# A change to a kernel

A Trainium2 kernel in Tile. Each change is traced through the code before it is run; then its result is given, and at the end why.

## The inputs

From the reference program:

~~~python
D_MODEL = 1024
BATCH = 1
SEQ = 512
DEPTH = 2
CHUNK = 64
N_META = 16
N_HEADS_A = 8
HEAD_DIM = 64
D_A = N_HEADS_A * HEAD_DIM
N_IDX_HEADS = 8
IDX_DIM = HEAD_DIM
TOPK_MAX = 256
POOL_WINDOWS = (2, 4, 8, 16)
N_POOL_GROUPS = len(POOL_WINDOWS)
D_B = D_MODEL // 2
POOL_GROUP_DIM = D_B // N_POOL_GROUPS
Q_BLOCK = 128
ROPE_THETA = 10000.0
EPS = 1e-6
NEG_INF = -1e30
IN_WIDTHS = (D_A, HEAD_DIM, HEAD_DIM, D_A, D_B, D_B, N_IDX_HEADS * IDX_DIM, IDX_DIM, N_IDX_HEADS, 2 * D_MODEL)
D_IN = sum(IN_WIDTHS)
kernel_name = 'hybrid_dsa_pool_gated_block'
_drawn_inputs = setup_inputs
def setup_inputs(seed: int = 0) -> dict:
    key = jax.random.key(seed)
    ks = jax.random.split(key, 12)
    def nrm(k, shape, scale):
        return scale * jax.random.normal(k, shape, jnp.float32)
    return {
        'x': nrm(ks[0], (BATCH, SEQ, D_MODEL), 1.0),
        'meta_tokens': nrm(ks[1], (N_META, D_MODEL), 1.0),
        'norm_gain': 1.0 + nrm(ks[2], (DEPTH, D_MODEL), 0.05),
        'w_in': nrm(ks[3], (DEPTH, D_MODEL, D_IN), D_MODEL ** -0.5),
        'q_norm_gain': 1.0 + nrm(ks[4], (DEPTH, HEAD_DIM), 0.05),
        'k_norm_gain': 1.0 + nrm(ks[5], (DEPTH, HEAD_DIM), 0.05),
        'pool_w': nrm(ks[6], (DEPTH, N_POOL_GROUPS, POOL_GROUP_DIM, POOL_GROUP_DIM), POOL_GROUP_DIM ** -0.5),
        'pool_b': nrm(ks[7], (DEPTH, D_B), 0.02),
        'pool_scale': 1.0 + nrm(ks[8], (DEPTH, D_B), 0.1),
        'w_branch_a': nrm(ks[9], (DEPTH, D_A, D_MODEL), D_A ** -0.5),
        'w_branch_b': nrm(ks[10], (DEPTH, D_B, D_MODEL), D_B ** -0.5),
        'w_out': nrm(ks[11], (DEPTH, D_MODEL, D_MODEL), D_MODEL ** -0.5),
    }
def setup_inputs(seed=0):
    import zlib
    import numpy as np
    out = dict(_drawn_inputs(seed))
    spreads = {}
    factors = {'q_norm_gain': 8.0, 'k_norm_gain': 8.0, 'pool_b': 6.016}
    for name, (base, spread) in spreads.items():
        noise = np.random.default_rng([zlib.crc32(name.encode()), seed]).standard_normal(out[name].shape)
        drawn = base * np.exp(spread * noise) if base else spread * noise
        out[name] = jnp.asarray(drawn.astype(out[name].dtype))
    for name, factor in factors.items():
        out[name] = (out[name] * factor).astype(out[name].dtype)
    return out
~~~

## The kernel

This version passes the check below. Parts that the changes do not touch are left out, as marked.

~~~python
from collections import deque
from contextlib import ExitStack, nullcontext
import concourse.bass as bass
import concourse.tile as tile
from concourse import mybir
from concourse._compat import with_exitstack
F32 = mybir.dt.float32
F32R = mybir.dt.float32r
AF = mybir.ActivationFunctionType
OP = mybir.AluOpType
AX = mybir.AxisListType
D = 1024
KT = D // 128
T = 528
NM = 16
NH = 8
HD = 64
EPS = 1e-6
BIG = 1e30
TAKEN = -3e38
IDX_SCALE = (NH ** -0.5) * (HD ** -0.5)
TOK = [(0, 16), (16, 128), (144, 128), (272, 128), (400, 128)]
HB = 272
NCOL = 968
LB = 6
PB = 4
R_ATT = ((1.4, 2.2), (1.6, 1.6))
FULL = 1.05
CAP = 1.5
SHARE = 0.8
W0 = 19
LAG0 = 2
LAG1 = 2
LAG2 = 3
LAG3 = 3
FI = 6
QN = 2
R_IDX = 3
UF = 2
QI = 3
LEAD = 5
NK = [144, 272, 400, 528]
KPARTS = [[(0, 144)], [(0, 272)], [(0, 400)], [(0, 272), (272, 256)]]
KV = 200
class Metered:
    def __init__(self, engine, cost):
        self.engine, self.cost, self.us = engine, cost, 0.0
    def __getattr__(self, name):
        fn = getattr(self.engine, name)
        def call(*a, **k):
            self.us += self.cost(name, *a)
            return fn(*a, **k)
        return call
def cols(ap):
    n = 1
    for d in ap.shape[1:]:
        n *= d
    return n
def pe_cost(name, out, a, b):
    if name == "transpose":
        return 0.082 if a.dtype == F32R else 0.107
    n = cols(b)
    if a.dtype == F32R:
        return max(n / 2167, 0.107)
    return 4 * n / 2400 / (2 if out.shape[0] <= 64 else 1)
def dve_cost(name, out, a=None, *rest):
    if name == "memset":
        return 0.08
    n = max(cols(out), cols(a))
    each = 0.00052 if name in ("tensor_copy", "tensor_scalar") else 0.00104
    return {"match_replace": 0.13, "tensor_tensor_reduce": 0.18}.get(name, 0.07) + n * each
@with_exitstack
def tile_block(ctx: ExitStack, tc: tile.TileContext, x, meta, w_in, pool_w, w_a, w_b, w_out, rows, hgain, c_tab, out):
# ... lines 74 to 76 left out
    one = ctx.enter_context(tc.tile_pool(name="one", bufs=1))
    wpool = ctx.enter_context(tc.tile_pool(name="wpool", bufs=2))
    tmp = ctx.enter_context(tc.tile_pool(name="tmp", bufs=2))
    psum = ctx.enter_context(tc.tile_pool(name="psum", bufs=4, space=bass.MemoryType.PSUM))
    ctx.enter_context(tc.manual_schedule(engines={mybir.EngineType.PE, mybir.EngineType.DVE}))
    def f(ap):
        return ap.bitcast(F32)
    BANKS = {"d": 3, "a": 4, "v": 1}
    def bank(tag, dt=F32):
        return psum.tile([128, 512], dt, tag=tag, name=tag, bufs=BANKS[tag])
    def w_rows(w, c0, cols):
        return w.rearrange("(k p) e -> p k e", p=128)[:, :, c0:c0 + cols]
# ... lines 89 to 91 left out
    for l in range(2):
        wi = w_rows(w_in[l], 0, w_in.shape[2])
        chunks.append([(wi[:, :, 2176:2432], 0)])
        plain.add(len(chunks))
        chunks.append([(wi[:, :, 512:640], 0), (wi[:, :, 2688:2816], 128)])
        mb = [3784, 4040, 4296, 4552]
# ... lines 98 to 105 left out
    W = {"load": 0, "prep": 0, "use": 0}
    raws, ready = {}, {}
    def w_place():
        c = W["load"]
        W["load"] += 1
        kt = chunks[c][0][0].shape[1]
        shape = [128, 2, 4, 128] if c in mixed else [128, kt // 2, 2048 // kt]
        raws[c] = [wpool.tile(shape, F32, tag="raw", name="raw", bufs=4) for s in range(2)]
        return c
    def w_fetch(c, s):
        kt = chunks[c][0][0].shape[1]
        if c in mixed:
            src = chunks[c][0][0]
            for eh in range(2):
                nc.sync.dma_start(raws[c][s][:, eh], src[:, 4 * s:4 * s + 4, eh * 128:eh * 128 + 128])
            return
        for src, o in chunks[c]:
            nc.sync.dma_start(raws[c][s][:, :, o:o + src.shape[2]], src[:, s * kt // 2:(s + 1) * kt // 2, :])
    def w_load():
        if W["load"] < len(chunks):
            c = w_place()
            for s in range(2):
                w_fetch(c, s)
# ... lines 129 to 132 left out
    def prep_one():
        popped[0] += 1
        prep_q.popleft()()
    def w_tile():
        return wpool.tile([128, 1024], F32R, tag="w", name="w", bufs=8)
    def w_prep_enqueue(casts_first=False, after=None):
        c = W["prep"]
        if c >= len(chunks):
            return
        W["prep"] += 1
        kt = chunks[c][0][0].shape[1]
        cols = 2048 // kt
        if c in plain:
            return
        ready[c] = {}
        if c in mixed:
            prep_q.extend(mixed_prep(c))
            return
        parts = ready[c] = ([], [])
        def split(which):
            t = w_tile().rearrange("p (k e) -> p k e", e=cols)
            parts[which].extend(t[:, k] for k in range(kt // 2))
            return t
        his = {}
        def high(s):
            his[s] = split(0)
            act.copy(his[s], raws[c][s])
        def low(s):
            dve.tensor_sub(split(1), raws[c][s], f(his[s]))
            if s == 1:
                del raws[c]
                w_load()
        def second():
            low(0)
            high(1)
        def minus(s):
            t = split(1)
            act.activation(t, raws[c][s], AF.Copy, scale=-1.0)
            gp.dma_start(t, raws[c][s], accum_op=OP.add)
        def plus(s):
            t = split(0)
            act.copy(t, raws[c][s])
            if s == 1:
                del raws[c]
                w_load()
                with tc.issue_after(added[0]):
                    first_sum(c + 1)
        def highs():
            with tc.issue_after(after) if after else nullcontext():
                high(0)
                high(1)
        if casts_first:
            prep_q.extend((highs, lambda: low(0), lambda: low(1)))
        elif c in by_dma:
            prep_q.extend((lambda: minus(0), lambda: minus(1), lambda: plus(0)))
            if c in metas:
                prep_q.append(lambda: meta_queries(metas[c], raws[c]))
            prep_q.append(lambda: plus(1))
        else:
            prep_q.extend((lambda: high(0), second, lambda: low(1)))
    added = [None]
    def first_sum(c):
        if c in mixed:
            gp.dma_start(raws[c][0][:, 1], raws[c][0][:, 0], accum_op=OP.add)
    def mixed_prep(c):
        r0, r1 = raws[c]
        blk = {"a11": r0[:, 0], "a21": r0[:, 1], "a12": r1[:, 0], "a22": r1[:, 1]}
        src = {"a11": "a11", "a12": "a12", "a22": "a22", "s3": "a21", "s2": "s2", "s1": "a11", "s4": "a12"}
        ops = ready[c]
        def hi(n):
            t = w_tile().rearrange("p (s k e) -> p s k e", s=2, k=4)
            ops[n] = t
            act.copy(t[:, 0], blk[src[n]])
        def lo(n):
            dve.tensor_sub(ops[n][:, 1], blk[src[n]], f(ops[n][:, 0]))
        def i0():
            hi("a12")
        def i1():
            lo("a12")
            blk["s2"] = tmp.tile([128, 544], F32, tag="L", name="s2", bufs=LB)[:, :512].rearrange(
                "p (k e) -> p k e", k=4)
            dve.tensor_add(blk["s2"], blk["a21"], blk["a22"])
            gp.dma_start(blk["a12"], blk["s2"], accum_op=OP.add)
            hi("a11")
        def i2():
            lo("a11")
            dve.tensor_sub(blk["a11"], blk["s2"], blk["a11"])
        def i3():
            hi("s2")
        def i4():
            lo("s2")
            hi("s1")
        def i5():
            lo("s1")
            hi("s3")
        def i6():
            lo("s3")
            hi("s4")
            first_sum(c + 1)
        def i7():
            lo("s4")
            hi("a22")
        def i8():
            lo("a22")
            del raws[c]
            w_load()
        def counted(fn):
            def item():
                fn()
                progress[c] += 1
            return item
        progress[c] = 0
        return [counted(fn) for fn in (i0, i1, i2, i3, i4, i5, i6, i7, i8)]
    def flush_prep():
        while prep_q:
            prep_one()
    def chunk(ahead=True):
        flush_prep()
        c = W["use"]
        W["use"] += 1
        if ahead:
            w_prep_enqueue()
        return ready.pop(c)
# ... lines 256 to 258 left out
    rate = [1]
    def later(fn, n=2):
        pend.append((count[0] + n, fn))
    def pump(n=1):
        for _ in range(n):
            while fill:
                try:
                    next(fill[0])
                    break
                except StopIteration:
                    fill.popleft()
# ... lines 270 to 272 left out
    def half_done():
        credit[0] += rate[0] / 2
        n = int(credit[0])
        credit[0] -= n
        pump(n)
    def group_done():
        count[0] += 1
        due = [p for p in pend if p[0] <= count[0]]
        for p in due:
            pend.remove(p)
        for p in due:
            p[1]()
        if prep_q and hold[0]:
            hold[0] -= 1
            prep_one()
        half_done()
        spare[0] += share[0] * (pe.us - seen[0]) - (dve.us - seen[1])
        spare[0] = min(spare[0], CAP)
        seen[0], seen[1] = pe.us, dve.us
        while spare[0] > 0 and sel:
            before = dve.us
            try:
                next(sel[0])
            except StopIteration:
                sel.popleft()
            spare[0] -= dve.us - before
        seen[1] = dve.us
    def flush():
        while pend:
            pend.popleft()[1]()
    def drain():
        while fill:
            pump()
    consts = one.tile([128, NCOL], F32, name="consts")
    par = one.tile([32, 128], F32, name="par")
    start = one.tile([128, 2, D], F32, tag="D", name="start")
    junk, mt = start[:, 0, :], start[:16, 1, :]
    dma = nc.sync.dma_start
    xt = one.tile([128, 4, D], F32, tag="C", name="xt")
# ... lines 312 to 316 left out
    warm = one.tile([128, 1], F32, name="warm")
    ones = one.tile([128, 1], F32, name="ones")
    dve.memset(ones, 1.0)
    act.activation(warm, ones, AF.Exp)
    idle = tmp.tile([128, 544], F32R, tag="L", name="idle", bufs=LB)
    dve.memset(f(idle[:, :256]), 0.0)
    dve.tensor_copy(idle[:, :256], f(idle[:, :256]))
    def spin(n):
        ps = bank("d")
        for _ in range(n):
            pe.matmul(ps[:, :256], idle[:, :128], idle[:, :256], start=True, stop=True)
    spin(W0)
    gains = one.tile([128, 2, 2, 64], F32, name="gains")
# ... lines 330 to 344 left out
    identr = one.tile([128, 128], F32R, name="identr")
    act.copy(identr, ident)
    mhalf = one.tile([128, 1], F32, name="mhalf")
    dve.memset(mhalf, -0.5)
    parT = one.tile([128, 32], F32, name="parT")
    fold = one.tile([128, 32], F32, name="fold")
    psc = one.tile([128, 8], F32, name="psc")
    RES = [one.tile([128, KT, T], F32, tag="R", name="res")]
    dram = ctx.enter_context(tc.tile_pool(name="dram", bufs=1, space=bass.MemoryType.DRAM))
    KK = one.tile([128, 2, T], F32R, name="KK")
    KI = {}
    V = one.tile([128, 4, 64], F32, name="V")
    VM = one.tile([16, 64], F32, name="VM")
    wab = one.tile([128, 4, NH], F32, name="wab")
    wsg = one.tile([128, 4, NH], F32, name="wsg")
    Cg = one.tile([128, 5, 64], F32, name="Cg")
    Sg = one.tile([128, 5, 64], F32, name="Sg")
    BV = one.tile([128, 4, 2, 64], F32, name="BV")
    RQ = one.tile([128, 4, NH], F32, name="RQ")
    qm = one.tile([128, NH, 16], F32R, name="qm")
    NR = one.tile([128, 4, NH], F32, name="NR")
    def small(n, name):
        return tmp.tile([128, n], F32, tag=f"sm{n}", name=name, bufs=6)
    def sheet(n, name):
        if n > HB:
            return tmp.tile([128, 544], F32, tag="L", name=name, bufs=LB)
        return tmp.tile([128, HB], F32, tag="tt", name=name, bufs=6)
    def tables(l, keys):
        if keys:
            gk = tmp.tile([128, 64], F32, tag="gk", name="gk", bufs=1)
            gp.tensor_scalar(gk, gains[:, 1, l], -0.125, None, op0=OP.mult)
        g = gk if keys else gains[:, 0, l]
        def bc(g):
            return g[:, None, :].to_broadcast([128, 5, 64])
        def sw(g):
            return g.rearrange("p (a d) -> p a d", a=2)[:, None, ::-1, :].to_broadcast([128, 5, 2, 32])
        s4 = stab.rearrange("p t (a d) -> p t a d", a=2)
        gp.tensor_tensor(Cg, ctab, bc(g), op=OP.mult)
        gp.tensor_tensor(Sg.rearrange("p t (a d) -> p t a d", a=2), s4, sw(g), op=OP.mult)
    def inv_rms(o, i, eng=gp, more=None):
        half = mhalf[:o.shape[0], :1].to_broadcast(list(o.shape))
        if more is not None:
            eng.tensor_scalar(o, i, more, EPS, op0=OP.add, op1=OP.add)
        elif i is not None:
            eng.tensor_scalar(o, i, EPS, None, op0=OP.add)
        return gp.tensor_tensor(o, o, half, op=OP.pow).ins
    hhi = one.tile([128, KT, T], F32R, name="hhi")
    hlo = one.tile([128, KT, T], F32R, name="hlo")
    H = hhi, hlo
    NF = [None]
    NM = []
    def norm_half(l, hf, rstd, lag=1, pool=(1, 3, 5, 7), warm_up=False):
        a, n = (0, HB) if hf == 0 else (HB, T - HB)
        rb = bank("a")
        for t in ((0, 1, 2) if hf == 0 else (3, 4)):
            s, m = TOK[t]
            if warm_up and t == 2:
                spin(3)
            pe.transpose(rb[:, s - a:s - a + m], rstd[:m, t:t + 1].to_broadcast([m, 128]), ident[:m, :m])
        if warm_up:
            spin(5)
        if hf == 0:
            NF[0] = [one.tile([128, 4, T], F32, tag=tag, name="nf") for tag in ("Ahi", "Alo")]
        nf = [NF[0][k // 4][:, k % 4, a:a + n] for k in range(KT)]
        for k in range(KT + lag):
            if k < KT:
                t = nf[k]
                dve.scalar_tensor_tensor(t, RES[0][:, k, a:a + n], parT[:, l * 8 + k:l * 8 + k + 1], rb[:, :n],
                                         op0=OP.mult, op1=OP.mult)
                end = act.copy(hhi[:, k, a:a + n], t)
            if k >= lag:
                j = k - lag
                (gp if j in pool else dve).tensor_sub(hlo[:, j, a:a + n], nf[j], f(hhi[:, j, a:a + n]))
        return end.ins
    def by_columns(ps, n, passes):
        for p, (h, w) in enumerate(passes):
            for k in range(KT):
                j = slice(32 * (k % 4), 32 * (k % 4) + 32)
                pe.matmul(ps[j, :n], h(k), w(k), start=p == 0 and k < 4, stop=p == len(passes) - 1 and k >= 4,
                          skip_group_check=True)
    def meta_sum(ps, n, then):
        part = tmp.tile([128, HB], F32, tag="tt", name="part", bufs=6)
        act.copy(part[:, :n], ps[:, :n])
        def add():
            total = bank("a")
            pe.matmul(total[:16, :n], fold[:, :16], part[:, :n], start=True, stop=True)
            then(total)
        later(add, 1)
    def meta_queries(g, raw):
        ps = bank("d")
        by_columns(ps, 256, [(lambda k: NM[k // 4][:, k % 4, :], lambda k: raw[k // 4][:, k % 4, :])])
        dst = qm[:, 4 * g:4 * g + 4, :]
        later(lambda: meta_sum(ps, 256, lambda total: q_post(0, total, True, dst, g)), 1)
# ... lines 438 to 451 left out
    def plain_mm(ps, t, k, raw):
        s, m = TOK[t]
        pe.matmul(ps[:m, :KV], NF[0][k // 4][:, k % 4, s:s + m], raw[k // 4][:, k % 4, :KV], start=k == 0,
                  stop=k == KT - 1)
    def plain_trio(raw, mid):
        pss = [bank("v"), bank("d"), bank("d")]
        for k in range(KT):
            for t in (1, 2):
                plain_mm(pss[t], t, k, raw)
        mid()
        by_columns(pss[0], KV, [(lambda k: NF[0][k // 4][:, k % 4, 0:32], lambda k: raw[k // 4][:, k % 4, :KV])])
        return pss
    def plain_group(t, raw):
        ps = bank("v" if t == 4 else "d")
        for k in range(KT):
            plain_mm(ps, t, k, raw)
            if k == 3:
                half_done()
        return ps
    def dense(w, mt_, a, n, rhs=H, kt=KT, late=False):
        ps = bank("d")
        c = slice(mt_ * 128, (mt_ + 1) * 128)
        steps = [(w[0], r, k) for k in range(kt) for r in rhs] + [(w[1], rhs[0], k) for k in range(kt)]
        if late:
            steps.sort(key=lambda e: e[2] == kt - 1 if late == "k" else e[1] is rhs[1])
        parts = max(n * kt // 1024, 1)
        for e, (ww, r, k) in enumerate(steps):
            pe.matmul(ps[:, :n], ww[k][:, c], r[:, k, a:a + n], start=e == 0, stop=e == len(steps) - 1)
            if (e + 1) % (len(steps) // parts) == 0 and e + 1 < len(steps):
                (group_done if (e + 1) * 4 // len(steps) == 2 and parts == 4 else half_done)()
        return ps
    def swapped(ap, h):
        return ap.rearrange("p (h a d) -> p h a d", h=h, a=2)[:, :, ::-1, :]
    def kv_post(l, t, ps):
        s, m = TOK[t]
        p2 = ps[:m, :256].rearrange("p (g c) -> p g c", g=2)[:, :, 0:64]
        sq = tmp.tile([128, 64], F32, tag="tt", name="sq", bufs=6)
        ss = small(1, "ss")
        act.activation(sq[:m], ps[:m, 0:64], AF.Square, scale=HD ** -0.5, accum_out=ss[:m])
        rk = small(1, "rk")
        inv_rms(rk[:m], ss[:m])
        t1 = tmp.tile([128, HB], F32, tag="tt", name="t1", bufs=6)
        t2 = tmp.tile([128, HB], F32, tag="tt", name="t2", bufs=6)
        v1 = t1[:m, :128].rearrange("p (g d) -> p g d", g=2)
        for g, (C, S) in enumerate(((Cg, Sg), (ctab, stab))):
            dve.tensor_tensor(v1[:, g], p2[:, g], C[:m, t], op=OP.mult)
            dve.tensor_tensor(t2[:m, 64 * g:64 * g + 64].rearrange("p (a d) -> p a d", a=2),
                              p2[:, g].rearrange("p (a d) -> p a d", a=2)[:, ::-1, :],
                              S[:m, t].rearrange("p (a d) -> p a d", a=2), op=OP.mult)
        if t:
            act.activation(V[:, t - 1, :], ps[:, 64:128], AF.Copy, scale=0.5)
            act.activation(wab[:, t - 1], ps[:, 192:200], AF.Abs, scale=IDX_SCALE)
            act.activation(wsg[:, t - 1], ps[:, 192:200], AF.Sign, scale=-1.0 if t == 1 else 1.0)
        else:
            act.activation(VM, ps[:m, 64:128], AF.Copy, scale=0.5)
            def meta_values():
                rp = bank("a")
                pe.matmul(rp[:, :64], repl, VM, start=True, stop=True)
                for h in range(NH):
                    dve.tensor_scalar(BV[:, h // 2, h % 2, :], rp[:, :64], hmask[:, h:h + 1], None, op0=OP.mult)
            later(meta_values, 3)
        gp.tensor_tensor(t1[:m, :128], t1[:m, :128], t2[:m, :128], op=OP.add)
        ks = tmp.tile([128, 4, 128], F32R, tag="P", name="ks", bufs=PB)
        k4 = ks[:m].rearrange("p (g a) (b d) -> p g a b d", g=2, b=2)
        b1 = v1[:, :, None, :].to_broadcast([m, 2, 2, 64])
        def second():
            dve.tensor_scalar(t1[:m, :64], t1[:m, :64], rk[:m], None, op0=OP.mult)
            act.copy(k4[:, :, 0], b1)
        def third():
            dve.tensor_sub(k4[:, :, 1], b1, f(k4[:, :, 0]))
        def trans():
            tp = bank("a", F32R)
            for j in range(4):
                pe.transpose(tp[:, j * 128:j * 128 + m], ks[:m, j, :], identr[:m, :m])
            t4 = f(tp).rearrange("p (g j c) -> p g j c", g=2, j=2)
            act.copy(KK[:, :, s:s + m], t4[:, 0, :, :m])
            act.copy(KI[0][:, :, s:s + m], t4[:, 1, :, :m])
        later(second, 1)
        later(third, 2)
        later(trans, 4)
    def q_post(t, ps, normed, dst, g=0):
        s, m = TOK[t]
        p3 = ps[:m, :256].rearrange("p (h d) -> p h d", h=4)
        t1 = tmp.tile([128, HB], F32, tag="tt", name="t1", bufs=6)
        t2 = tmp.tile([128, HB], F32, tag="tt", name="t2", bufs=6)
        v1 = t1[:m, :256].rearrange("p (h d) -> p h d", h=4)
        C, S = (Cg[:m, t], Sg[:m, t]) if normed else (ctab[:m, t], stab[:m, t])
# ... lines 539 to 541 left out
        if normed:
            sq = tmp.tile([128, HB], F32, tag="tt", name="sq", bufs=6)
# ... lines 544 to 546 left out
        def norms():
            dve.tensor_reduce(ss[:m], sq[:m, :256].rearrange("p (h d) -> p h d", h=4), axis=AX.X, op=OP.add)
            inv_rms(rq[:m] if t == 0 else RQ[:, t - 1, 4 * g:4 * g + 4], ss[:m], dve)
        if normed and t == 0:
            norms()
        added[0] = gp.tensor_tensor(t1[:m, :256], t1[:m, :256], t2[:m, :256], op=OP.add).ins
        if normed:
            qs = tmp.tile([128, 544], F32R, tag="L", name="qs", bufs=LB)[:, :512].rearrange("p (h c) -> p h c", h=4)
        else:
            qs = tmp.tile([128, 4, 128], F32R, tag="P", name="qs", bufs=PB)
        def second():
            if normed and t == 0:
                dve.tensor_tensor(v1, v1, rq[:m, :, None].to_broadcast([m, 4, 64]), op=OP.mult)
            act.copy(qs[:m, :, 0:64], v1)
            if normed and t:
                norms()
        def third():
            dve.tensor_sub(qs[:m, :, 64:128], v1, f(qs[:m, :, 0:64]))
        def trans():
            tp = bank("a", F32R)
            for h in range(4):
                pe.transpose(tp[:, h * 128:h * 128 + m], qs[:m, h, :], identr[:m, :m])
            act.copy(dst, f(tp).rearrange("p (h c) -> p h c", h=4)[:, :, :m])
        later(second, 1)
        later(third, QN if normed else QI)
        later(trans, QN + 1 if normed else QI + 1)
    SC = {}
    def index_steps(i, g, qS):
        n = NK[i]
        for hh in range(4):
            h = 4 * g + hh
            r = tmp.tile([128, 544], F32, tag="L", name="r", bufs=LB)
            for o, w in KPARTS[i]:
                ps = bank("a")
                pe.matmul(ps[:, :w], qS[:, hh, :], KI[0][:, 0, o:o + w], start=True, stop=False)
                pe.matmul(ps[:, :w], qS[:, hh, :], KI[0][:, 1, o:o + w], start=False, stop=True)
                e = min(w, n - o)
                act.activation(r[:, n - 1::-1] if i == 0 else r[:, o:o + e], ps[:, :e], AF.Relu,
                               scale=wab[:, i, h:h + 1])
            later(lambda h=h, r=r: accumulate(i, h, r), 1)
            yield
    def accumulate(i, h, r):
        n = NK[i]
        if h == 0:
            SC[i] = tmp.tile([128, n], F32, tag=f"sc{i}", name=f"sc{i}", bufs=1)
            dve.tensor_scalar(SC[i], r[:, :n], wsg[:, i, 0:1], 0.0, op0=OP.mult, op1=OP.add)
        else:
            dve.scalar_tensor_tensor(SC[i], r[:, :n], wsg[:, i, h:h + 1], SC[i], op0=OP.mult, op1=OP.add)
        if h == NH - 1:
            if i == 0:
# ... lines 597 to 617 left out
    QS = {}
    SIL = {}
    split_q = []
    def attention(ensure, later_rate):
        st, pvs, pms, turned = {}, {}, {}, []
        def logits(u):
            i, j = divmod(u, 4)
            if j == 0:
                ensure(i)
                pms[i] = tmp.tile([128, NH, 16], F32, tag="pm", name="pm")
                dve.tensor_scalar(NR[:, i], RQ[:, i], -1.0, None, op0=OP.mult)
            st[u] = []
            for hh in range(2):
                h = 2 * j + hh
                qS = QS[i, h // 4][:, h % 4, :]
                for pi, (o, w) in enumerate(KPARTS[i]):
                    ps = bank("a")
                    pe.matmul(ps[:, :w], qS, KK[:, 0, o:o + w], start=True, stop=False)
                    pe.matmul(ps[:, :w], qS, KK[:, 1, o:o + w], start=False, stop=True)
                    st[u].append((hh, pi, o, w, ps))
        def soft(u):
# ... lines 639 to 641 left out
            L = {}
            for hh, pi, o, w, ps in st[u]:
                if pi == 0:
                    L[hh] = tmp.tile([128, 544], F32, tag="L", name="lt", bufs=LB)
                e = min(w, n - o)
                dve.tensor_tensor_reduce(L[hh][:, o:o + e], ps[:, :e], SC[i][:, n - 1::-1] if i == 0 else SC[i][:, o:o + e], 1.0,
                                         3e38 if pi == 0 else mn[:, hh:hh + 1], op0=OP.add, op1=OP.min,
                                         accum_out=mn[:, hh:hh + 1])
            dve.tensor_tensor(mn, mn, RQ[:, i, 2 * j:2 * j + 2], op=OP.mult)
# ... lines 651 to 655 left out
        def scale(u):
# ... lines 657 to 661 left out
            for hh in range(2):
                if i >= 2 and hh == 0:
                    dve.tensor_scalar(L[hh][:, 16:n], L[hh][:, 16:n], rs[:, hh:hh + 1], None, op0=OP.mult)
                else:
                    act.activation(L[hh][:, 16:n], L[hh][:, 16:n], AF.Copy, scale=rs[:, hh:hh + 1])
                (gp if j < 3 else dve).tensor_scalar(pms[i][:, 2 * j + hh, :], L[hh][:, 0:16], rs[:, hh:hh + 1], None, op0=OP.mult)
            st[u] = L
        def turn(u):
            i = u // 4
            L = st[u]
            pts = []
            for b0 in range(1, i + 2, 2):
# ... lines 674 to 679 left out
                pt = tmp.tile([128, 4, 128], F32, tag="P", name="pt", bufs=PB)
# ... lines 681 to 683 left out
        def values(u):
            i, j = divmod(u, 4)
            if j == 0:
                pvs[i] = bank("v")
            for bs, pt in st.pop(u):
                for x_, b in enumerate(bs):
                    for p in range(2):
                        pe.matmul(pvs[i][64 * p:64 * p + 64, j * 128:(j + 1) * 128], V[:, b - 1, :],
                                  pt[:, 2 * x_ + p, :], start=j == 0 and b == 1, stop=False, skip_group_check=True)
        def meta_turn(i):
            tp = bank("a")
            pe.transpose(tp[:, :128], pms[i].rearrange("p h c -> p (h c)"), ident)
            pt = tmp.tile([128, 128], F32, tag="ptm", name="ptm", bufs=1)
            act.copy(pt, tp[:, :128])
            pms[i] = pt
        def meta_values(i):
            for j in range(4):
                pe.matmul(pvs[i][:, j * 128:(j + 1) * 128], BV[:, j].rearrange("p a d -> p (a d)"), pms[i],
                          start=False, stop=True, skip_group_check=True)
        def gated(i):
            s = TOK[i + 1][0]
            dst = SIL["a"][:, :, s:s + 128]
            dve.tensor_tensor(dst, pvs[i].rearrange("p (a c) -> p a c", a=4), dst, op=OP.mult)
            split_q.append((s, 128))
        for u in range(-1, 17):
            while u == 4 and not SIL["ready"]:
                yield
            if u == 7:
# ... lines 712 to 736 left out
    def meta_attn(qm):
        ps = bank("a")
        q = qm.rearrange("p h c -> p (h c)")
        pe.matmul(ps[:, :16], q, KK[:, 0, 0:16], start=True, stop=False)
        pe.matmul(ps[:, :16], q, KK[:, 1, 0:16], start=False, stop=True)
        yield
        mn, sm = small(1, "mmn"), small(1, "msm")
        lt = tmp.tile([128, 544], F32, tag="L", name="lt", bufs=LB)
# ... lines 745 to 753 left out
        pt = tmp.tile([128, 4, 2, 16], F32, tag="P", name="pt", bufs=PB)
# ... lines 755 to 764 left out
    def sums_of_h(l, s0, n2):
        ts_ = one.tile([128, 2, 2, 4, T // 2], F32R, tag="R", name="hsum")
        c0, c1 = slice(s0, s0 + n2), slice(s0 + n2, s0 + 2 * n2)
        far = dram.tile([128, 2, 2, 2, n2], F32, name=f"far{l}")
        nf = NF[0]
        t1_ = []
        def sums(g):
            k = slice(2 * g, 2 * g + 2)
            a0, a1, b0, b1 = nf[0][:, k, c0], nf[0][:, k, c1], nf[1][:, k, c0], nf[1][:, k, c1]
            dve.tensor_tensor(a0, a0, a1, op=OP.subtract)
            dve.tensor_tensor(a1, b1, a1, op=OP.subtract)
            dve.scalar_tensor_tensor(b1, b1, -1.0, a0, op0=OP.mult, op1=OP.subtract)
            dma(far[:, 0, g], a0)
            act.copy(ts_[:, 1, 0, k, :n2], a1)
            act.copy(ts_[:, 0, 0, k, :n2], b1)
        def lows(g):
            k = slice(2 * g, 2 * g + 2)
            a1, b0, b1 = nf[0][:, k, c1], nf[1][:, k, c0], nf[1][:, k, c1]
            dve.scalar_tensor_tensor(b0, b1, -1.0, b0, op0=OP.mult, op1=OP.subtract)
            dma(far[:, 1, g], b0)
            dve.tensor_sub(ts_[:, 1, 1, k, :n2], a1, f(ts_[:, 1, 0, k, :n2]))
            dve.tensor_sub(ts_[:, 0, 1, k, :n2], b1, f(ts_[:, 0, 0, k, :n2]))
        back = {}
        def fetch(w, g):
            if (w, g) == (0, 1):
                back[w, g] = [(slice(k, k + 1), sheet(n2, "hsheet")[:, None, :n2]) for k in (2, 3)]
            else:
                t = sheet(T, "hsheet")
                back[w, g] = [(slice(2 * g, 2 * g + 2), t[:, :2 * n2].rearrange("p (k c) -> p k c", k=2))]
            for k, t in back[w, g]:
                dma(t, far[:, w, g, k.start - 2 * g:k.stop - 2 * g])
        def high(w, g):
            if w == 0 and not t1_:
                t1_.append(one.tile([128, 2, 4, T // 2], F32R, tag="Alo", name="hsum1"))
            for k, t in back[w, g]:
                act.copy(H[0][:, k, c1] if w else t1_[0][:, 0, k, :n2], t)
        def low(w, g):
            for k, t in back.pop((w, g)):
                hi, lo = [H[s][:, k, c1] if w else t1_[0][:, s, k, :n2] for s in range(2)]
                dve.tensor_sub(lo, t, f(hi))
# ... lines 805 to 807 left out
        def last_sum():
            for g in range(2):
                high(0, g)
            for g in range(2):
                low(0, g)
        operands = {
            "a11": lambda s, k: H[s][:, k, c0],
            "a12": lambda s, k: H[s][:, 4 + k, c0],
            "s4": lambda s, k: H[s][:, 4 + k, c1],
            "s1": lambda s, k: t1_[0][:, s, k, :n2],
            "s2": lambda s, k: ts_[:, 0, s, k, :n2],
# ... lines 819 to 822 left out
    ROLES = [(0, 1, 2), (2, 0, 1), (1, 2, 0)]
    NEEDS = {"a11": 2, "a12": 2, "s2": 4, "s1": 5, "s3": 6, "s4": 7, "a22": 8}
    def mix_gates(sa, zb, ta, s0, n2, operands, splits, alos):
        base = popped[0] - progress[W["use"]]
        for q in range(-2, 8):
# ... lines 828 to 834 left out
            U, S, X = (bs[r] for r in ROLES[(q + 2) % 3])
            done = [0]
            def product(ps, name, start):
                while progress[c] <= NEEDS[name]:
                    prep_one()
                B, wt = operands[name], ops[name]
                for k in range(4):
                    for e, (x, y) in enumerate(((0, 0), (0, 1), (1, 0))):
                        pe.matmul(ps[:, :n2], wt[:, x, k], B(y, k), start=start and k == e == 0,
                                  stop=k == 3 and e == 2, skip_group_check=True)
            def end():
                done[0] += 1
                group_done()
                while prep_q and (popped[0] < base + 9 * (q + 2) + LEAD + done[0] * 9 // 7 or (q == 7 and done[0] > 4)):
                    prep_one()
            def gate(eh, t, src, in_sheet):
                j = 2 * q + eh
                sign = -1.0 if eh else 1.0
                cs = slice(s0 + t * n2, s0 + (t + 1) * n2)
                if q < 0:
                    th = sheet(n2, "th")[:, :n2]
                    act.activation(th, src, AF.Tanh, scale=0.5)
                    d = sa[:, j + 4, cs]
                    later(lambda: dve.scalar_tensor_tensor(d, th, sign, src, op0=OP.add, op1=OP.mult),
                          3 if in_sheet else 2)
                elif q < 4:
                    th = src if in_sheet else sheet(n2, "th")[:, :n2]
                    act.activation(th, src, AF.Tanh, scale=0.5 * sign)
                    d = zb[:, j, cs]
                    later(lambda: dve.scalar_tensor_tensor(d, th, 1.0, d, op0=OP.add, op1=OP.mult), 2)
                else:
                    act.activation(ta[j - KT][:, cs], src, AF.Tanh, scale=0.5 * sign)
            def total(eh, t, ps, part):
                cs = slice(s0 + t * n2, s0 + (t + 1) * n2)
                o = sa[:, 2 * q + eh + 4, cs] if q < 0 else sheet(n2, "c")[:, :n2]
                dve.tensor_tensor(o, ps[:, :n2], part, op=OP.add)
                gate(eh, t, o, True)
            def out(ps, name):
                o = sheet(n2, name)[:, :n2]
                act.copy(o, ps[:, :n2])
                return o
            if q >= 4:
                for j in (2 * q - KT, 2 * q + 1 - KT):
                    ta[j] = tmp.tile([128, T], F32, tag="B", name="ta", bufs=8)
            product(U, "a11", True)
            p1 = out(U, "p1")
            end()
            product(X, "a12", True)
            end()
            product(U, "s2", False)
            u = out(U, "u2")
            total(0, 0, X, p1)
            end()
            product(S, "s1", True)
            p5 = out(S, "p5")
            end()
            if q == 7:
                alos()
            product(U, "s3", False)
            total(1, 1, U, p5)
            end()
            product(S, "s4", False)
            total(0, 1, S, u)
            end()
            product(U, "a22", False)
            gate(1, 0, U[:, :n2], False)
            end()
            splits()
            ready.pop(c)
            if q == -1:
                later(lambda: SIL.update(ready=True), 4)
    ss0 = one.tile([128, 5], F32, name="ss0")
    rstd = one.tile([128, 5], F32, name="rstd0")
    dve.memset(ss0, 1.0)
    ss1 = one.tile([128, 1], F32, name="ss1")
    def x_half(hf, after=None):
        a, n = (0, HB) if hf == 0 else (HB, T - HB)
        ts_ = (0, 1, 2) if hf == 0 else (3, 4)
        raised = None
        for t in ts_:
            s, m = TOK[t]
            src = mt if t == 0 else xt[:, t - 1, :]
            if t == 2:
                dve.tensor_tensor_reduce(RES[0].rearrange("p k t -> p (k t)")[:, :D // 2], src[:, :D // 2],
                                         src[:, :D // 2], 1.0 / D, 0.0, op0=OP.mult, op1=OP.add,
                                         accum_out=ss0[:m, t:t + 1])
                squared = act.activation(junk[:m, :D // 2], src[:, D // 2:], AF.Square, scale=D ** -0.5,
                                         accum_out=ss1[:m]).ins
            else:
                with tc.issue_after(after) if after else nullcontext():
                    squared = act.activation(junk[:m], src, AF.Square, scale=D ** -0.5, accum_out=ss0[:m, t:t + 1]).ins
        for c in (slice(0, 2), slice(2, 3)) if hf == 0 else (slice(3, 5),):
            with tc.issue_after(raised) if raised else nullcontext():
                raised = inv_rms(rstd[:, c], ss0[:, c], more=ss1 if c.start == 2 else None)
        for t in (1, 0, 2) if hf == 0 else ts_:
            s, m = TOK[t]
            src = mt if t == 0 else xt[:, t - 1, :]
            kk = KT if t == 0 else 4
            for k0 in range(0, KT, kk):
                tp = bank("v" if t == 0 else "a")
                for k in range(kk):
                    c = (k0 + k) * 128
                    pe.transpose(tp[:, k * m:(k + 1) * m], src[:, c:c + 128], ident[:m, :m])
                with tc.issue_after(squared):
                    (act.copy if (t, k0) in ((1, 4), (2, 0), (3, 4), (4, 4)) else dve.tensor_copy)(
                        RES[0][:, k0:k0 + kk, s:s + m], tp[:, :kk * m].rearrange("p (k c) -> p k c", k=kk))
    x_half(0)
    tp = bank("d")
    pe.transpose(tp[:, :32], par, ident[:32, :32])
    dve.tensor_copy(parT, tp[:, :32])
    halved = norm_half(0, 0, rstd, KT, (), True)
    for b in range(2):
        NM.append(tmp.tile([128, 4, 32], F32, tag="pm", name="nm"))
        act.copy(NM[b], NF[0][b][:, :, 0:32])
    dve.tensor_scalar(psc, parT[:, 24:32], 0.5, None, op0=OP.mult)
    dve.tensor_reduce(fold, ident.rearrange("p (j c) -> p c j", j=4), axis=AX.X, op=OP.add)
    tables(0, True)
    hooks = {0: lambda: None}
    for l in range(2):
        full = [(0, 0, HB, 0), (1, HB, T - HB, 0)]
        halves = full if l == 0 else [(1, 16, T - 16, 0)]
        KI[0] = one.tile([128, 2, T], F32R, tag="C", name="KI")
        rate[0], share[0] = R_IDX, FULL
        def index_queries(t, g, w, mid=None):
            qi = tmp.tile([128, 4, 128], F32R, tag="B", name="qi", bufs=8)
            ps = tok_group(t, w, mid)
            later(lambda: q_post(t, ps, False, qi), 1)
            later(lambda: fill.append(index_steps(t - 1, g, qi)), FI)
        kv = W["use"] + 1
        pss = plain_trio(raws[kv], hooks[0])
        if l == 0:
            w_prep_enqueue(True)
        w = chunk()
        W["use"] += 1
        if l == 0:
            x_half(1, halved)
        for t in (1, 2):
            later(lambda t=t, ps=pss[t]: kv_post(l, t, ps), 1)
        later(lambda ps=pss[0]: meta_sum(ps, KV, lambda total: kv_post(l, 0, total)), 1)
        group_done()
        for what, t in (("q", 1), ("q", 2), ("k", 3), ("k", 4), ("q", 3), ("q", 4)):
            if what == "k":
                ps = plain_group(t, raws[kv])
                later(lambda t=t, ps=ps: kv_post(l, t, ps), 1)
            else:
                index_queries(t, 0, w, hooks[1] if (l, t) == (1, 1) else None)
                if (l, t) == (0, 1):
                    halved = norm_half(0, 1, rstd, LAG1)
            group_done()
            if (what, t) == ("k", 3):
                w_prep_enqueue(True, None if l else halved)
            if (what, t) == ("k", 4):
                del raws[kv]
                w_load()
        w = chunk()
        kept = dram.tile([128, KT, T], F32, name=f"kept{l}")
        for t in range(1, 5):
            index_queries(t, 1, w)
            for k in (2 * t - 2, 2 * t - 1):
# ... lines 994 to 996 left out
        early, late, last_sum, operands = sums_of_h(l, s0, n2)
        def queries(g):
            w = chunk()
            for t in range(1, 5):
                dst = QS[t - 1, g] = tmp.tile([128, 4, 128], F32R, tag="B", name="qq", bufs=8)
                ps = tok_group(t, w)
                later(lambda t=t, ps=ps, dst=dst: q_post(t, ps, True, dst, g), 1)
                group_done()
        tables(l, False)
        sb = one.tile([128, 4, T], F32, tag="D", name="silb")
        for c in range(2):
            w = chunk()
            for mi in range(2):
                j = 2 * c + mi
                for hf, a, n, o in halves:
                    ps = dense(w, mi, a, n)
                    th = sheet(n, "th")
                    act.activation(th[:, :n], ps[:, :n], AF.Tanh, scale=0.5)
                    later(lambda th=th, ps=ps, j=j, a=a, n=n: dve.scalar_tensor_tensor(
                        sb[:, j, a:a + n], th[:, :n], 1.0, ps[:, :n], op0=OP.add, op1=OP.mult), 1)
                    group_done()
                    if hf and early:
                        early.popleft()()
        pw = tmp.tile([128, 4, 128], F32, tag="B", name="pw", bufs=8)
        nc.sync.dma_start(pw, pool_w[l].rearrange("g c d -> c g d"))
        mhi = one.tile([128, 4, T], F32R, tag="Ahi", name="mhi")
        mlo = one.tile([128, 4, T], F32R, tag="Alo", name="mlo")
        def finish(j, u, cur):
            dve.scalar_tensor_tensor(cur[:, 16:544], cur[:, 16:544], 1.0 / (2 << j), u[:, 16:544], op0=OP.mult,
                                     op1=OP.subtract)
        def mix(j, u, pj, l=l, pw=pw, sb=sb, mhi=mhi, mlo=mlo, halves=halves):
# ... lines 1028 to 1034 left out
            def second():
                for (hf, a, n, o), ps in zip(halves, pss):
                    d = sb[:, j, a:a + n]
                    dve.scalar_tensor_tensor(d, ps[:, :n], b, d, op0=OP.add, op1=OP.mult)
                    act.activation(mhi[:, j, a:a + n], d, AF.Copy, scale=s)
            def third():
                for hf, a, n, o in halves:
                    dve.scalar_tensor_tensor(mlo[:, j, a:a + n], sb[:, j, a:a + n], s, f(mhi[:, j, a:a + n]),
                                             op0=OP.mult, op1=OP.subtract)
            later(second, 1)
            later(third, 2)
        drain()
        for c in (1, 0):
            w = chunk()
            for mi in (1, 0):
                j = 2 * c + mi
                u = tmp.tile([128, 544], F32, tag="L", name="u", bufs=LB)
# ... lines 1052 to 1057 left out
                for e in range(j + 1):
                    d = 1 << e
                    lo_ = 2 * d - 1
                    nxt = other if other is not None else tmp.tile([128, 544], F32, tag="L", name="us", bufs=LB)
                    gp.tensor_tensor(nxt[:, lo_:544], cur[:, lo_:544], cur[:, lo_ - d:544 - d], op=OP.add)
                    other = cur if cur is not u else None
                    cur = nxt
                gp.tensor_tensor(cur[:, 16:32], cur[:, 16:32], rect[:, j, :], op=OP.mult)
                later(lambda j=j, u=u, cur=cur: finish(j, u, cur), UF + j // 2)
                later(lambda j=j, u=u, cur=cur: mix(j, u, cur), UF + 1 + j // 2)
        zb = one.tile([128, KT, T], F32, tag="C", name="zb")
        ta = {}
        queries(0)
        queries(1)
        sa = one.tile([128, 4, T], F32, tag="D", name="sila")
        SIL.update(a=sa, ready=False)
        def attend():
            def ensure(i):
                while len(sel) > (1 if i < 2 else 0):
                    try:
                        next(sel[0])
                    except StopIteration:
                        sel.popleft()
            yield from attention(ensure, R_ATT[l][1])
            if l == 0:
                yield from meta_attn(qm)
# ... lines 1084 to 1103 left out
        ahi = one.tile([128, 4, T], F32R, tag="Ahi", name="ahi")
        alo = one.tile([128, 4, T], F32R, tag="Alo", name="alo")
        alo_q = []
        def splits():
            while split_q:
                a, n = split_q.pop(0)
                act.copy(ahi[:, :, a:a + n], sa[:, :, a:a + n])
                alo_q.append((a, n))
        def alos(keep=0):
            while len(alo_q) > keep:
                a, n = alo_q.pop(0)
                dve.tensor_sub(alo[:, :, a:a + n], sa[:, :, a:a + n], f(ahi[:, :, a:a + n]))
# ... lines 1116 to 1120 left out
        for c in range(2):
            w = chunk()
            for mi in range(4):
                j = 4 * c + mi
                for hf, a, n, o in (halves if l == 0 else [(0, 16, HB - 16, 0), (1, HB, T - HB, 0)]):
                    ps = dense(w, mi, a, n, (ahi, alo), 4, True)
                    d = ta[j][:, a:a + n]
                    dve.scalar_tensor_tensor(d, d, 1.0, ps[:, :n], op0=OP.add, op1=OP.mult)
                    dve.tensor_add(d, d, zb[:, j, a:a + n])
                    act.copy(hhi[:, j, a:a + n], d)
# ... lines 1131 to 1136 left out
                if c == 0:
                    if mi == 0:
                        RES[0] = one.tile([128, KT, T], F32, tag="R", name="res")
                    for k in (2 * mi, 2 * mi + 1):
                        dma(RES[0][:, k, :], kept[:, k, :])
        if l == 0:
            with tc.issue_after(pool_end.ins):
                tables(1, True)
            sq = tmp.tile([128, 544], F32, tag="L", name="sqs", bufs=LB)
            mm = one.tile([128, 5], F32, name="msq")
            dve.memset(mm, 1.0)
            def out_group(w, mi, j, halves):
                for hf, a, n, o in halves:
                    ps = dense(w, mi, a, n, late="k" if j == hf == 0 else False)
                    d = RES[0][:, j, a:a + n]
                    dve.scalar_tensor_tensor(d, ps[:, :n], 0.5, d, op0=OP.mult, op1=OP.add)
                    if j == 0:
                        act.activation(sq[:, a:a + n], d, AF.Square, scale=D ** -0.5)
                    elif j < KT - 1:
                        t = tmp.tile([128, HB], F32, tag="tt", name="tq", bufs=6)
                        act.activation(t[:, :n], d, AF.Square, scale=D ** -0.5)
                        gp.tensor_tensor(sq[:, a:a + n], sq[:, a:a + n], t[:, :n], op=OP.add)
                    else:
                        t = last[hf] = tmp.tile([128, HB], F32, tag="tt", name="tl", bufs=6)
# ... lines 1161 to 1163 left out
            def stats(hf):
                sp = bank("a")
                for t in ((0, 1, 2) if hf == 0 else (3, 4)):
                    s, m = TOK[t]
                    o = s - hf * HB
                    pe.matmul(sp[:m, t:t + 1], sq[:, s:s + m], ones, start=True, stop=False)
                    pe.matmul(sp[:m, t:t + 1], last[hf][:, o:o + m], ones, start=False, stop=True)
                c = slice(0, 3) if hf == 0 else slice(3, 5)
                for m, cc in ((16, slice(0, 1)), (128, slice(1, 3))) if hf == 0 else ((128, c),):
                    dve.tensor_scalar(mm[:m, cc], sp[:m, cc], EPS, None, op0=OP.add)
                inv_rms(mm[:, c], None)
# ... lines 1175 to 1191 left out
        else:
            for c in range(4):
                w = chunk()
                for t in range(1, 5):
# ... lines 1196 to 1201 left out
                    rt = tmp.tile([128, HB], F32, tag="tt", name="rt", bufs=6)
# ... lines 1203 to 1210 left out
                    ot = tmp.tile([128, HB], F32, tag="tt", name="ot", bufs=6)
# ... lines 1212 to 1214 left out
_INS = ['x', 'meta_tokens', 'w_in', 'pool_w', 'w_branch_a', 'w_branch_b', 'w_out']
_OUT = (1, 512, 1024)
_INV_FREQ = [
# ... lines 1218 to 1221 left out
def _tables():
# ... lines 1223 to 1233 left out
    tab[:16, 192:320] = np.tile(np.eye(16), (1, 8))
# ... lines 1235 to 1239 left out
def kernel(**inputs):
# ... lines 1241 to 1249 left out
    for name, a in given:
        arrays[f"in_{name}_dram"] = a
        args.append(nc.dram_tensor(f"in_{name}_dram", a.shape, mybir.dt.from_np(a.dtype), kind="ExternalInput").ap())
    args.append(nc.dram_tensor("out_0_dram", _OUT, F32, kind="ExternalOutput").ap())
# ... lines 1254 to 1258 left out
~~~

## The check

Each version is built for the chip and then run in the instruction-level simulator with its race detector on. The run must end, and the outputs must be finite and agree with the reference within bounds. A version can fail by a data race, a semaphore race, a deadlock, NaN or inf, wrong values, a read of memory that it has not written, or a refusal by the build. The simulator fills memory that was never written with NaN and refuses most reads of bytes that still belong to an earlier tile. Tile gives a tile its slot at its first write; tiles of one tag take their slots in the order in which the code first writes them, while other ready work may be reordered; a deadlock over slots is found when the kernel is built. The race detector takes semaphore waits and drains, with what follows from them, as order. Queue order serves between TensorE's matmuls and transposes, except in the row-tile case below; on another engine it does not order a compute instruction's write after an earlier compute instruction's read, whatever the distance. It also counts as data races, when nothing orders them, two engines on one PSUM bank and 32-partition quadrant, reads included; two matmuls from different row tiles of one tiling mode into one bank and quadrant; and two Pool instructions in which different Q7 cores both read or both write the same 16 partitions, the cores being counted from each operand's start partition. A wait on an engine's compute instruction covers its earlier compute instructions. Most reads of SBUF or PSUM bytes last written under another tensor's name are refused, padding included.

## Change 1, to the kernel above

~~~diff
--- before.py
+++ after.py
@@ -698,8 +698,10 @@
             pms[i] = pt
         def meta_values(i):
             for j in range(4):
-                pe.matmul(pvs[i][:, j * 128:(j + 1) * 128], BV[:, j].rearrange("p a d -> p (a d)"), pms[i],
-                          start=False, stop=True, skip_group_check=True)
+                for p in range(2):
+                    r = slice(32 * j, 32 * j + 32)
+                    pe.matmul(pvs[i][64 * p:64 * p + 64, j * 128:(j + 1) * 128], BV[r, j, p, :], pms[i][r, :],
+                              start=False, stop=True, skip_group_check=True)
         def gated(i):
             s = TOK[i + 1][0]
             dst = SIL["a"][:, :, s:s + 128]
~~~

### Trace

1. The diff has one hunk, in `attention`'s `meta_values(i)`. Four matmuls (one per `j`) with K=128 and M=128 become eight. Each takes `BV[r, j, p, :]` as stationary operand, shape [32, 64], and `pms[i][r, :]` as moving operand, shape [32, 128], with `r = slice(32 * j, 32 * j + 32)`. Each writes `pvs[i][64 * p:64 * p + 64, j * 128:(j + 1) * 128]`, in the single bank of tag "v". No pool tag, tile or semaphore line changes.

2. Are the dropped rows all zero? `BV[:, h // 2, h % 2, :]` is `rp` times `hmask[:, h:h + 1]`, and `repl` comes from a table `np.tile(np.eye(16), (1, 8))`, so row 16h+c of `rp` holds meta value c. `pms[i]` has shape [128, NH, 16] before its transpose, so its transposed row is 16h+c too. The `hmask` contents are in left-out lines of `_tables`, but the old K=128 product is the per-head sum only if mask h keeps rows 16h to 16h+15. For j=0, p=0, h=0 uses rows 0-15; for j=0, p=1, h=1 uses rows 16-31; both are inside 0-31. For j=2, heads 4 and 5 use rows 64-95. For j=3, heads 6 and 7 use rows 96-127. Only zero products are dropped, so the intended sum is unchanged.

3. Is the output mapping the same? The old stationary operand was `"p a d -> p (a d)"`, so output partition 64a+d came from `BV[:, j, a, d]`. The new p=0 writes partitions 0-63 and p=1 writes 64-127 from the same elements. The columns are unchanged. The mapping holds.

4. Are the operands legal? Both SBUF operands start at partition 32j, namely 0, 32, 64 or 96, and agree with each other. The output starts at 0 or 64. The Trainium skill's TensorE page allows row and column positions at those starts. Both inputs are F32 (`pt` and `BV`), the output is F32, and N=128 fits in one bank. No printed rule refuses these operands.

5. Are the written-bits right? `values(u)` opens with `start=j == 0 and b == 1` for each p, which clears the bank's bits on the quadrants of that half; later matmuls of `values` set them for each column block. With `start=False` the new matmuls then add onto the partial sums. The caller of `meta_values` is in left-out lines, but the hunk does not alter its place. M=64 covers whole quadrants, so no inactive partition is touched. Accumulation intent survives.

6. Which row tiles write which quadrants? For i=0, first trip (j=0, p=0): rows 0-31, output partitions 0-63, columns 0-127. Next (0, 1): rows 0-31, output 64-127. Third (1, 0): rows 32-63, output 0-63, columns 128-255. Middle trip (2, 0): rows 64-95, output 0-63, columns 256-383. Last (3, 1): rows 96-127, output 64-127, columns 384-511. All eight have one tile shape, 32 rows by 64 columns, and all write one 2 KiB bank.

7. Does anything order (0, 0) before (1, 0)? They sit in row tiles 0 and 32 and both write quadrants 0 and 1 of the "v" bank. Between them stands only (0, 1), another PE matmul; there is no semaphore, drain or other engine's work in the loop. PE is under `manual_schedule`, so they go out in this order. In-order issue does not serve here: the Trainium skill's PSUM page states that different row tiles may not access one bank at the same time, that software must synchronise them, and that such writes from one tiling mode into one bank and quadrant raised a collision when measured. Disjoint columns do not help, since the conflict is by bank and quadrant.

8. Would automatic dependency tracking insert a wait? It gives two TensorE instructions queue order only, and its same-bank safety excepts writes from different row tiles unless each has its own PSUM tile. Here all share `pvs[i]`. Nothing printed closes the pair; (0, 1) against (1, 1) repeats it on quadrants 2 and 3.

9. Do the neighbours add anything? `values` uses K=128, spanning all rows, another tiling mode. `gated(i)` reads `pvs[i]` on DVE, and its tracked dependency on the bank's TensorE writers waits for the last matmul. The reads of `pt` follow its ACT copy in `meta_turn`. These close.

10. Weighing: values, shapes and bits appear sound, and a build refusal has no printed support. The row-tile conflict is in straight-line issue for every block i and depends on no schedule. The forecast is a data race in PSUM, first between the j=0 and j=1 matmuls of `meta_values`.

Verdict before the run: it fails with a data race (chance of passing: 4 in 100).

### Result

The version failed with a data race.

~~~text
PsumBankConflict: PSUM bank conflict (core 0): PE WRITE(v_3209) and the earlier PE WRITE(v_3209) both use PSUM bank 7, partitions 0-31, and nothing orders them: the earlier instruction is PE instruction #1603 and engine PE is only synchronized with PE instructions through #1566. PSUM collision: two Tensor Engine matmuls from different row tiles (stationary operands at SBUF partitions 0 and 32, tiling mode 32x64) write the same PSUM bank quadrant (partitions 0-63 and 0-63) without ordering. The PE array runs different row tiles of one tiling mode concurrently; on trn2 this is NRT error 1004 (PSUM_COLLISION) at 4 or more fp32 columns per matmul and silently wrong sums at 1-2 columns.
Prior Instruction I-3218 :  PE Matmult out=[dt.float32@v_3209_set:[[512, 64], [1, 128]]] in=[dt.float32@ptm_3122_set:[[128, 32], [1, 128]], dt.float32@BV_137_set:[[512, 32], [1, 64]]] start_tensor_calc=False stop_tensor_calc=True tile_size=(32, 64) tile_position=(0, 0) 
Current Instruction I-3220 :  PE Matmult out=[dt.float32@v_3209_set+128:[[512, 64], [1, 128]]] in=[dt.float32@ptm_3122_set+4096:[[128, 32], [1, 128]], dt.float32@BV_137_set+16512:[[512, 32], [1, 64]]] start_tensor_calc=False stop_tensor_calc=True tile_size=(32, 64) tile_position=(32, 0) 
~~~

## Trying a fix

Steps 6 to 8 already found this: I-3218 is (j=0, p=0) at row tile (0, 0), I-3220 is (1, 0) at (32, 0), both into `v_3209`, bank 7, partitions 0-63, with PE synchronised only through #1566. A repair must complete each `j` pair before the next row tile starts.

~~~diff
--- before.py
+++ after.py
@@ -703,4 +703,6 @@
                     pe.matmul(pvs[i][64 * p:64 * p + 64, j * 128:(j + 1) * 128], BV[r, j, p, :], pms[i][r, :],
                               start=False, stop=True, skip_group_check=True)
+                if j < 3:
+                    act.copy(warm, pvs[i][:, j * 128:j * 128 + 1])
         def gated(i):
             s = TOK[i + 1][0]
~~~

The `act.copy` reads one column that both matmuls of trip `j` wrote, so it waits for them. The next trip writes the same bank from another engine, so it waits for that read. This orders row tiles 0, 32, 64 and 96; `gated(i)` follows the last. `warm` adds no space and no slot, and no printed line reads it. The remaining risk is a left-out use of `warm` or a changed ScalarE order, which weighs little. Chance of passing: 88 in 100.

The patched version passed the check.

The pass confirms that a ScalarE read between trips supplies the missing order; the patched version was not run on a chip. It is a cure. It gives up overlap between row tiles and adds three copies per block whose result no printed line reads. "must complete each `j` pair" is too strong: separate banks or one row tile would also serve. "`gated(i)` follows the last" rests on left-out callers. No other printed place needs mending.

## Why change 1 failed

The deciding rule, from the Trainium skill's PSUM page, is that different row tiles of one tiling mode may not write one bank and quadrant unsynchronised. Before the change, each K=128 matmul spanned all rows, so queue order was enough. A chip would be harmed too: the message gives error 1004 for such writes at 4 or more fp32 columns per matmul, and these write 128 (this kernel was not run on a chip).

The trace in hindsight. The forecast before the run of the change was right, and step 7 decided it with the row tiles and columns of step 6. Step 8's question, whether a wait would be inserted, is settled by "nothing orders them". Step 4's expectation of no build refusal is settled, since the kernel reached the detector. Step 2 rested on the left-out contents of `hmask` and on linking `repl` to the printed `np.tile(np.eye(16), (1, 8))`, and step 5 on an unseen caller. The pass of the patched version, which keeps the 32-row slices, supports both for the checked inputs through the output bounds. The repeat on partitions 64-127 in step 8 was not reported separately; the patch orders that pair as well.

To carry over. When a change slices a matmul into pieces that occupy different row tiles, list the row tile, bank and quadrants of each piece: different row tiles of one tiling mode writing one bank and quadrant need an order between them, and neither queue order nor disjoint columns supplies it.
